# A change to a kernel

A Trainium2 kernel in Tile. Each change is traced through the code before it is run; then its result is given, and at the end why.

## The inputs

From the reference program:

~~~python
D_MODEL = 1024
BATCH = 1
SEQ = 256
DEPTH = 2
POOL_WINDOWS = (2, 4, 8, 16)
N_POOL_GROUPS = len(POOL_WINDOWS)
POOL_WIDTH = D_MODEL // 2
POOL_GROUP = POOL_WIDTH // N_POOL_GROUPS
RET_HEADS = 4
RET_QK_DIM = 64
RET_V_DIM = 128
RET_WIDTH = RET_HEADS * RET_V_DIM
RET_CHUNK = 128
ROPE_BASE = 10000.0
AB_SPLITS = (POOL_WIDTH,
             POOL_WIDTH + RET_HEADS * RET_QK_DIM,
             POOL_WIDTH + 2 * RET_HEADS * RET_QK_DIM,
             POOL_WIDTH + 2 * RET_HEADS * RET_QK_DIM + RET_WIDTH)
AB_IN = POOL_WIDTH + 2 * RET_HEADS * RET_QK_DIM + 2 * RET_WIDTH
AB_OUT_IN = POOL_WIDTH + RET_WIDTH
HGRN_HEADS = 8
HGRN_EXPAND = 128
HGRN_FDIM = HGRN_HEADS * HGRN_EXPAND
HGRN_V_DIM = D_MODEL // HGRN_HEADS
HGRN_CHUNK = 32
C_SPLITS = (HGRN_FDIM, 2 * HGRN_FDIM, 2 * HGRN_FDIM + D_MODEL)
C_IN = 2 * HGRN_FDIM + 2 * D_MODEL
PEER_HEADS = 8
PEER_NKEYS = 128
PEER_EXPERTS = PEER_NKEYS * PEER_NKEYS
PEER_KEY_DIM = 256
PEER_HALF = PEER_KEY_DIM // 2
def setup_inputs(seed=0):
    out = dict(first_inputs(seed))
    for name, value in second_inputs(seed + 1).items():
        if name != "x":
            out[name + "_2"] = value
    return out
def setup_inputs(seed=0):
    import zlib
    import numpy as np
    out = dict(_drawn_inputs(seed))
    spreads = {}
    factors = {'pool_scale': 3.306, 'ret_norm_g': 3.698, 'hgrn_norm_g': 4.118}
    for name, (base, spread) in spreads.items():
        noise = np.random.default_rng([zlib.crc32(name.encode()), seed]).standard_normal(out[name].shape)
        drawn = base * np.exp(spread * noise) if base else spread * noise
        out[name] = jnp.asarray(drawn.astype(out[name].dtype))
    for name, factor in factors.items():
        out[name] = (out[name] * factor).astype(out[name].dtype)
    return out
~~~

## The kernel

This version passes the check below. Parts that the changes do not touch are left out, as marked.

~~~python
import math
from contextlib import ExitStack, nullcontext
import numpy as np
import concourse.bass as bass
import concourse.tile as tile
from concourse import mybir
from concourse.masks import make_identity
from concourse._compat import with_exitstack
F32 = mybir.dt.float32
F32R = mybir.dt.float32r
F16 = mybir.dt.float16
U32 = mybir.dt.uint32
AF = mybir.ActivationFunctionType
ALU = mybir.AluOpType
AX = mybir.AxisListType.X
P = 128
T = 256
NT = 2
D = 1024
KT = D // P
META = 16
L = META + T
NCHUNK = 64
HEADS = 8
TOPK = 16
ALPHA = 4 ** 0.25
LN_EPS = 1e-5
EPS = 1e-6
LOWEST = -3.0e38
TG = 8
GSCALE = 1024.0
URGENT = 400
POOL_EVERY = 3
TAIL = 4
NEXT = 1
BG_TOP = 1250
BG_GATE = 1250
HALVES = slice(0, 512), slice(512, 1024)
class Kern:
    def __init__(self, ctx, tc, a):
        self.tc, self.nc, self.a = tc, tc.nc, a
        pool = lambda name, bufs, **kw: ctx.enter_context(tc.tile_pool(name=name, bufs=bufs, **kw))
        self.const = pool("const", 1)
        self.slots = pool("slots", 4)
        self.ring = pool("ring", 2)
        self.xt = pool("xt", 1)
        self.res = pool("res", 1)
        self.ohp = pool("ohp", 2)
        self.small = pool("small", 2)
        self.dram = pool("dram", 2, space=bass.MemoryType.DRAM)
        self.pacc = pool("pacc", 4, space=bass.MemoryType.PSUM)
        self.pmm = pool("pmm", 4, space=bass.MemoryType.PSUM)
        self.queue = []
        nc = self.nc
        self.ident = self.const.tile([P, P], F32, name="ident")
        make_identity(nc, self.ident)
        self.eps_ln = self.const.tile([P, 1], F32, name="eps_ln")
        nc.vector.memset(self.eps_ln, LN_EPS)
        self.eps_rms = self.const.tile([P, 1], F32, name="eps_rms")
        nc.vector.memset(self.eps_rms, EPS)
    def tables(self):
        nc = self.nc
        self.iota_exp = self.const.tile([P, P, TG], F16, name="iota_exp")
        self.iota16 = self.const.tile([P, TOPK], F32, name="iota16")
        nc.gpsimd.dma_start(out=self.iota16, in_=self.a["c_iota"][0:TOPK].partition_broadcast(P))
        ior = self.small.tile([P, P], F32, name="ior", bufs=1)
        nc.gpsimd.dma_start(out=ior, in_=self.a["c_iota"].partition_broadcast(P))
        nc.gpsimd.tensor_copy(self.iota_exp, ior.unsqueeze(2).to_broadcast([P, P, TG]))
    def mm(self):
        return self.pmm.tile([P, 512], F32, tag="mm", name="mm")
    def acc(self):
        return [self.pacc.tile([P, 512], F32, tag="acc", name="acc") for _ in range(2)]
    def slot(self):
        return Carve(self.slots.tile([P, 8192], F32, tag="slot", name="slot"))
    def xsplit_tiles(self):
        xh = self.xt.tile([P, KT, L], F32R, tag="xh", name="xh")
        xl = self.xt.tile([P, KT, L], F32R, tag="xl", name="xl")
        return xh, xl
    def tick(self):
        for g in list(self.queue):
            if next(g, self) is self:
                self.queue.remove(g)
    def drain(self):
        while self.queue:
            self.tick()
    def paced(self, work, budget):
        credit = 0.0
        while True:
            credit += budget
            with self.tc.issue_after(self.last.ins):
                while credit > 0:
                    c = next(work, self)
                    if c is self:
                        return
                    if not c:
# ... lines 96 to 98 left out
            yield
    def behind(self, ins):
        return self.tc.issue_after(ins.ins) if ins is not None else nullcontext()
    def later(self, work):
        while True:
            with self.behind(self.last), self.behind(self.last_hi), self.behind(self.last_load):
                if next(work, self) is self:
                    return
            yield
    def split(self, hi, lo, src, scale=None):
        nc = self.nc
        if scale is None:
            self.last_copy = nc.scalar.copy(hi, src)
            return nc.vector.tensor_sub(lo, src, hi)
        else:
            nc.scalar.activation(hi, src, AF.Copy, scale=scale)
            return nc.vector.scalar_tensor_tensor(lo, src, scale, hi.bitcast(F32), op0=ALU.mult, op1=ALU.subtract)
    def feed(self, plan):
        self.pool_every = 0
        def pieces():
            n = 0
            for dram, ends in plan:
                for c in range(dram.shape[0]):
                    r = self.ring.tile([P, 1024], F32, tag="raw", name="raw", bufs=4)
                    i = c - (dram.shape[0] - TAIL)
                    if ends and i >= 0:
                        if i == 0:
                            tail = self.slot().take([TAIL, 2, 1024]).bitcast(F32R)
                        hi, lo = tail[:, i, 0], tail[:, i, 1]
                    else:
                        hi = self.ring.tile([P, 1024], F32R, tag="hi", name="hi", bufs=3)
                        lo = self.ring.tile([P, 1024], F32R, tag="lo", name="lo", bufs=3)
                    self.last_load = self.nc.sync.dma_start(out=r, in_=dram[c])
                    n += 1
                    if self.pool_every and n % self.pool_every == 0:
                        self.nc.scalar.copy(hi, r)
                        self.nc.gpsimd.tensor_sub(lo, r, hi)
                    else:
                        self.last = self.split(hi, lo, r)
                        self.last_hi = self.last_copy
                    yield hi, lo
        self.pieces = pieces()
        self.ahead = []
    def look(self, n, after=None):
        with ExitStack() as st:
            if after is not None:
                st.enter_context(self.tc.issue_after(after.ins))
            while len(self.ahead) < n:
                self.ahead.append(next(self.pieces, None))
    def wsplit(self, k=None):
        self.look(3)
        t = self.ahead.pop(0)
        return t if k is None else tuple(x.rearrange("p (k n) -> p k n", k=k) for x in t)
    def to_dmajor(self, xh, xl, src, off, rows, scale_cols=None):
        nc = self.nc
        n = src.shape[-1] // P
        per = min(512 // rows, n)
        last = None
        for k0 in range(0, n, per):
            ps = self.mm()
            m = min(per, n - k0)
            for i in range(m):
                k = k0 + i
                nc.tensor.transpose(ps[:, i * rows:(i + 1) * rows], src[:, k * P:(k + 1) * P],
                                    self.ident[:rows, :rows])
            if scale_cols is None:
                v = ps[:, :m * rows].rearrange("p (k t) -> p k t", k=m)
                last = self.split(xh[:, k0:k0 + m, off:off + rows], xl[:, k0:k0 + m, off:off + rows], v)
            else:
                for i in range(m):
                    k = k0 + i
                    last = self.split(xh[:, k, off:off + rows], xl[:, k, off:off + rows],
                                      ps[:, i * rows:(i + 1) * rows], scale=scale_cols[:, k:k + 1])
        return last
    def mm3(self, out, lhs, rhs, first, last):
        (ah, al), (bh, bl) = lhs, rhs
        nc = self.nc
        nc.tensor.matmul(out, ah, bh, start=first, stop=False)
        nc.tensor.matmul(out, ah, bl, start=False, stop=False)
        return nc.tensor.matmul(out, al, bh, start=False, stop=last)
    def bcast_row(self, out, dram_row):
        self.nc.sync.dma_start(out=out, in_=dram_row.partition_broadcast(P))
    def rstd(self, out, var, eps, scale=1.0):
        nc = self.nc
        self.last_sqrt = nc.scalar.activation(out, var, AF.Sqrt, bias=eps[:out.shape[0]], scale=scale)
        nc.vector.reciprocal(out, out)
    def preload_sqrt(self):
        t = self.small.tile([P, 1], F32, name="warm")
        self.tc.keep_in_program_order(self.nc.scalar.activation(t, self.eps_ln, AF.Sqrt))
    def moments(self, src, rows=P):
        nc = self.nc
        st = self.small.tile([P, 2, 6], F32, name="st")
        for i in range(2):
            nc.vector.bn_stats(out=st[:rows, i], in_=src[:, i * 512:(i + 1) * 512])
        mv = self.small.tile([P, 2], F32, name="mv")
        nc.vector.bn_aggr(out=mv[:rows], in_=st[:rows].rearrange("p a b -> p (a b)"))
        return mv
    def scale_rows(self, y, src, tb, scale, row, op):
        nc = self.nc
        if tb:
            return nc.vector.scalar_tensor_tensor(y, src, scale, row, op0=ALU.mult, op1=op)
        nc.scalar.mul(y, src, scale)
        return nc.gpsimd.tensor_tensor(y, y, row, op=op)
    def turn(self, x, n, after):
        for tb in range(NT):
            with self.behind(after), self.behind(self.last_sqrt), self.behind(self.last_mm):
                for i, e in enumerate(HALVES):
                    last = self.to_dmajor(x[0][:, 4 * i:], x[1][:, 4 * i:], n[:, tb, e], META + tb * P, P)
        self.look(3, last)
        return last
    def layer_norm(self, h, pre, gb, x, then=None, n=None):
        nc = self.nc
        st = [self.small.tile([P, 2, 6], F32, name="st") for _ in range(NT)]
        def add(tb, i):
            hv = h[:, tb, HALVES[i]]
            nc.vector.scalar_tensor_tensor(hv, hv, ALPHA, pre[tb][i], op0=ALU.mult, op1=ALU.add)
            return nc.vector.bn_stats(out=st[tb][:, i], in_=hv)
        def scale(tb):
            mv = self.small.tile([P, 2], F32, name="mv")
            rs = self.small.tile([P, 1], F32, name="rs")
            nc.vector.bn_aggr(out=mv, in_=st[tb].rearrange("p a b -> p (a b)"))
            self.last_sqrt = nc.scalar.activation(rs, mv[:, 1:2], AF.Sqrt, bias=self.eps_ln)
            last = None
            for i, e in enumerate(HALVES):
                hv = h[:, tb, e]
                with self.behind(last if tb else None):
                    nc.vector.scalar_tensor_tensor(hv, hv, mv[:, 0:1], gb[:, 0, e], op0=ALU.subtract, op1=ALU.mult)
                if i == 0:
                    nc.vector.reciprocal(rs, rs)
                last = self.scale_rows(hv, hv, tb, rs, gb[:, 1, e], ALU.add)
            return last
        with self.tc.high_priority(URGENT):
            for i in range(2):
                add(0, i)
            scale(0)
            for i in range(2):
                first = add(1, i)
            if then:
                with self.behind(first):
                    then(0)
            last = scale(1)
            if then:
                last = then(1)
            return self.turn(x, h if n is None else n, last)
    def rms_norm(self, h, row, n, tb):
        nc = self.nc
        ss = self.small.tile([P, 2], F32, name="ss2")
        for i, e in enumerate(HALVES):
            nc.scalar.activation(n[:, tb, e], h[:, tb, e], AF.Square, accum_out=ss[:, i:i + 1])
        rs = self.small.tile([P, 1], F32, name="rs")
        nc.vector.tensor_add(rs, ss[:, 0:1], ss[:, 1:2])
        self.rstd(rs, rs, self.eps_rms, scale=1.0 / D)
        for e in HALVES:
            last = self.scale_rows(n[:, tb, e], h[:, tb, e], tb, rs, row[:, e], ALU.mult)
        return last
    def rms_scale(self, src, rows=P):
        nc = self.nc
        mv = self.moments(src, rows)
        rs = self.small.tile([P, 1], F32, name="rs")
        nc.vector.scalar_tensor_tensor(rs[:rows], mv[:rows, 0:1], mv[:rows, 0:1], mv[:rows, 1:2],
                                       op0=ALU.mult, op1=ALU.add)
        self.rstd(rs[:rows], rs[:rows], self.eps_rms)
        return rs
    def load_rows(self, w, *rows):
        t = w.take([len(rows), D])
        for i, r in enumerate(rows):
            self.bcast_row(t[:, i], r)
        return t
    def spill(self, h):
        d = self.dram.tile([P, NT, D], F32, tag="h", name="hd")
        self.nc.gpsimd.dma_start(out=d, in_=h)
        return d
    def reload(self, w, d):
        h = w.take([NT, D])
        self.nc.gpsimd.dma_start(out=h, in_=d)
        return h
    def opening(self, groups):
        n = [len(g[1]) for g in groups]
        at = [0] * len(groups)
        for part in range(3):
            for i, (out, terms) in enumerate(groups):
                for a, b, p in terms:
                    if p == part:
                        self.nc.tensor.matmul(out, a, b, start=at[i] == 0, stop=at[i] == n[i] - 1)
                        at[i] += 1
    def first_tok(self, xh, xl):
        ps = [self.mm()[:, :256] for _ in range(NT)]
        ws = [self.wsplit(4) for _ in range(2)]
        groups = []
        for tb in range(NT):
            t = slice(META + tb * P, META + (tb + 1) * P)
            terms = []
            for k in range(KT):
                hi, lo = (w[:, k % 4] for w in ws[k // 4])
                terms += [(xh[:, k, t], hi, 0), (xl[:, k, t], hi, 1), (xh[:, k, t], lo, 2)]
            groups.append((ps[tb], terms))
        self.opening(groups)
        self.tick()
        self.tick()
        return ps
    def first_dm(self, xh, xl, off):
        groups = []
        for _ in range(2):
            hi, lo = self.wsplit(KT)
            terms = []
            for k in range(KT):
                terms += [(hi[:, k], xh[:, k, off:], 0), (hi[:, k], xl[:, k, off:], 1), (lo[:, k], xh[:, k, off:], 2)]
            groups.append((self.mm()[:, :L - off], terms))
        self.opening(groups)
        self.tick()
        self.tick()
        return [g[0] for g in groups]
    def proj_tok(self, xh, xl):
        ps = [self.mm()[:, :256] for _ in range(NT)]
        for kk in range(0, KT, 4):
            hi, lo = self.wsplit(4)
            for tb in range(NT):
                t = slice(META + tb * P, META + (tb + 1) * P)
                for i in range(4):
                    k = kk + i
                    self.mm3(ps[tb], (xh[:, k, t], xl[:, k, t]), (hi[:, i], lo[:, i]), k == 0, k == KT - 1)
            self.tick()
        return ps
    def proj_dm(self, xh, xl, off):
        hi, lo = self.wsplit(KT)
        ps = self.mm()[:, :L - off]
        for k in range(KT):
            self.mm3(ps, (hi[:, k], lo[:, k]), (xh[:, k, off:], xl[:, k, off:]), k == 0, k == KT - 1)
        self.tick()
        return ps
    def out_rows(self, n, y, accs, after=lambda k: None):
        def row(yk, w, tb, m, k):
            t, e = slice(tb * P, (tb + 1) * P), slice(m * 512, (m + 1) * 512)
            return self.mm3(accs[tb][m], (yk[0][:, t], yk[1][:, t]), (w[0][:, e], w[1][:, e]), k == 0, k == n - 1)
        nxt = y(0)
        for k in range(n - TAIL):
            cur, nxt = nxt, y(k + 1)
            w = self.wsplit()
            for tb in range(NT):
                for m in range(2):
                    row(cur, w, tb, m, k)
            self.tick()
            after(k)
        ys = [nxt] + [y(k) for k in range(n - TAIL + 1, n)]
        self.look(TAIL + NEXT)
        ws = [self.ahead.pop(0) for _ in range(TAIL)]
        for tb in range(NT):
            for m in range(2):
                for i in range(TAIL):
                    self.last_mm = row(ys[i], ws[i], tb, m, n - TAIL + i)
    def peer(self, xh, xl, keys, late):
        nc = self.nc
        ks = self.slot()
        sc = self.slot()
        keysT = ks.take([HEADS, 2, P])
        nc.sync.dma_start(out=keysT, in_=keys)
        qsb = [ks.take([2, T]) for _ in range(2)]
        dec = ks.take([NT, 3, P])
        ku = ks.take([NT, 2, P]).bitcast(U32)
        it = ks.take([NT, HEADS * TOPK]).bitcast(F16).rearrange("p b (h i k) -> p b h i k", h=HEADS, i=2)
        eq = ks.take([NT, P * TOPK // 2]).bitcast(F16).rearrange("p b (s k) -> p b s k", k=TOPK)
        S = sc.take([HEADS, NT, 2, P])
        V = sc.take([NT, HEADS, 2, TOPK])
        I = sc.take([NT, HEADS, 2, TOPK]).bitcast(U32)
# ... lines 363 to 366 left out
        trs = self.res.tile([P, 4, T], F16, tag="trs", name="trs")
        def top16(vals, idx, src, wk):
            n = 340 if src.shape[-1] > P else 210
            nc.vector.max(out=vals[:, 0:8], in_=src)
            yield n
            nc.vector.max_index(out=idx[:, 0:8], in_max=vals[:, 0:8], in_values=src)
            yield n
            nc.vector.match_replace(out=wk, in_to_replace=vals[:, 0:8], in_values=src, imm_value=LOWEST)
            yield n
            nc.vector.max(out=vals[:, 8:16], in_=wk)
            yield n
            nc.vector.max_index(out=idx[:, 8:16], in_max=vals[:, 8:16], in_values=wk)
            yield n
        def abreast(gens):
            while gens:
                for g in list(gens):
                    c = next(g, self)
                    if c is self:
                        gens.remove(g)
                    else:
                        yield c
        def retrieve(h):
            yield from abreast([top16(V[:, tb, h, p], I[:, tb, h, p], S[:, h, tb, p], work[:, tb, p])
                                for tb in range(NT) for p in range(2)])
            for tb in range(NT):
                nc.vector.tensor_add(cand[:, tb], V[:, tb, h, 0].unsqueeze(2).to_broadcast([P, TOPK, TOPK]),
                                     V[:, tb, h, 1].unsqueeze(1).to_broadcast([P, TOPK, TOPK]))
                yield 340
            yield from abreast([top16(best[:, tb, h], pos[:, tb, h], cand[:, tb].rearrange("p a b -> p (a b)"),
                                      work[:, tb].rearrange("p a b -> p (a b)")) for tb in range(NT)])
        def finish(tb):
            f, kt, eqt, itt = dec[:, tb], ku[:, tb], eq[:, tb], it[:, tb]
            g = f[:, 2].rearrange("p (h k) -> p h k", h=HEADS)
            sm = self.small.tile([P, HEADS, 1], F32, tag="sm", name="sm")
            nc.vector.tensor_sub(g, best[:, tb], best[:, tb, :, 0:1].to_broadcast([P, HEADS, TOPK]))
            nc.scalar.activation(g, g, AF.Exp)
            pf = pos[:, tb].rearrange("p h k -> p (h k)")
            nc.vector.tensor_single_scalar(kt[:, 0], pf, 4, op=ALU.logical_shift_right)
            nc.vector.tensor_single_scalar(kt[:, 1], pf, TOPK - 1, op=ALU.bitwise_and)
            yield 600
            nc.vector.tensor_copy(f[:, 0:2], kt)
            nc.vector.tensor_copy(itt, I[:, tb])
            yield 500
            for p in range(2):
                e4 = eqt.rearrange("p (h s) k -> p h s k", h=HEADS)
                for i in range(2):
                    s = slice(i * 64, (i + 1) * 64)
                    nc.vector.tensor_tensor(eqt[:, s], f[:, p, s].unsqueeze(2).to_broadcast([P, 64, TOPK]),
                                            self.iota16.unsqueeze(1).to_broadcast([P, 64, TOPK]), op=ALU.is_equal)
                    yield 1150
                    hs = slice(i * 4, (i + 1) * 4)
                    nc.vector.tensor_tensor(e4[:, hs], e4[:, hs],
                                            itt[:, hs, p].unsqueeze(2).to_broadcast([P, 4, TOPK, TOPK]), op=ALU.mult)
                    yield 600
                    nc.vector.tensor_reduce(out=f[:, p, s].unsqueeze(2), in_=eqt[:, s], axis=AX, op=ALU.add)
                    yield 1150
            nc.vector.tensor_reduce(out=sm, in_=g, axis=AX, op=ALU.add)
            nc.vector.reciprocal(sm, sm)
            nc.vector.tensor_scalar_mul(sm, sm, GSCALE)
            nc.vector.tensor_mul(g, g, sm.to_broadcast([P, HEADS, TOPK]))
            yield 800
            yield 0
            ps = self.mm()
            for i in range(3):
                nc.tensor.transpose(ps[:, i * P:(i + 1) * P], f[:, i], self.ident)
            c = slice(tb * P, (tb + 1) * P)
            nc.scalar.copy(trs[:, 0:2, c], ps[:, :256].rearrange("p (i t) -> p i t", i=2))
            gt = ps[:, 256:384]
            nc.vector.tensor_copy(trs[:, 2, c], gt)
            nc.vector.tensor_sub(trs[:, 3, c], gt, trs[:, 2, c])
            yield 500
        ready = []
        def retrieval():
            for h in range(HEADS):
                while len(ready) <= h:
                    yield 0
                yield from retrieve(h)
            yield from abreast([finish(0), finish(1)])
        def similar(h, q):
            qs = qsb[h % 2]
            for i in range(2):
                nc.scalar.copy(qs[:, i], q[i])
            yield
            s = self.mm().rearrange("p (t i n) -> p t i n", t=NT, i=2)
            for tb in range(NT):
                for p in range(2):
                    nc.tensor.matmul(s[:, tb, p], qs[:, p, tb * P:(tb + 1) * P], keysT[:, h, p], start=True, stop=True)
            nc.scalar.copy(S[:, h], s)
            ready.append(h)
        def product():
            ps = self.mm().rearrange("p (i t) -> p i t", i=2)
            for i in range(2):
                hi, lo = self.wsplit(KT)
                for k in range(KT):
                    self.mm3(ps[:, i], (hi[:, k], lo[:, k]), (xh[:, k, META:], xl[:, k, META:]), k == 0, k == KT - 1)
                self.tick()
            return ps
        self.queue.append(self.paced(retrieval(), BG_TOP))
        for h in range(HEADS):
            if h == 0:
                q = self.first_dm(xh, xl, META)
            else:
                q = product()
                q = [q[:, 0], q[:, 1]]
            self.queue.append(similar(h, q))
        act = [None] * 4
        half = NCHUNK // 2
        def scores(c):
            q, j = divmod(2 * c, 32)
            if j == 0:
                act[q] = self.slot().take([32, T])
            ps = product()
            nc.scalar.activation(act[q][:, j:j + 2], ps, AF.Gelu)
        def onehots(hf, tg):
            ts = slice(tg * TG, (tg + 1) * TG)
            oh2 = self.ohp.tile([P, P, TG], F16, tag="oh2", name="oh2")
            gs = [self.ohp.tile([P, 64, TG], F16, tag=f"g{i}", name="g") for i in range(2)]
# ... lines 484 to 492 left out
        def apply(hf, ts, oh2, gs):
            G = self.mm().rearrange("p (t j) -> p t j", t=TG)
            for t in range(TG):
                for i in range(2):
                    nc.tensor.matmul(G[:, t], oh2[:, :, t], gs[i][:, :, t], start=i == 0, stop=i == 1)
            for q in range(2):
                v = act[2 * hf + q][:, :, ts].rearrange("p j t -> p t j")
                nc.vector.scalar_tensor_tensor(v, G[:, :, q * 32:(q + 1) * 32], 1.0 / GSCALE, v,
                                               op0=ALU.mult, op1=ALU.mult)
        def gates(hf):
            last = None
            for tg in range(T // TG + 1):
                cur = onehots(hf, tg) if tg < T // TG else None
                yield 1700
                if last:
                    apply(hf, *last)
                    yield 700
                last = cur
        def coef(e):
            q, j = divmod(e, 32)
            ch = self.ring.tile([P, T], F32R, tag="ch", name="ch", bufs=4)
            cl = self.ring.tile([P, T], F32R, tag="cl", name="cl", bufs=4)
            self.split(ch, cl, act[q][:, j])
            return ch, cl
        for c in range(half):
            scores(c)
        self.drain()
        self.queue.append(self.paced(gates(0), BG_GATE))
        for c in range(half, NCHUNK):
            scores(c)
        self.drain()
        self.queue.append(self.paced(gates(1), BG_GATE))
        accs = [self.acc() for _ in range(NT)]
        def after(e):
            if e == NCHUNK - 3:
                self.drain()
            if e == 40:
                self.queue.append(self.later(late(accs)))
            if e == 2 * NCHUNK - 8:
                self.preload_sqrt()
        self.out_rows(2 * NCHUNK, coef, accs, after)
        return accs
    def mixer_ab(self, xh, xl):
        nc, a = self.nc, self.a
        A, B, Y = self.slot(), self.slot(), self.slot()
# ... lines 538 to 554 left out
        def rotate(dst, ps, tb):
            hv = lambda t: t.rearrange("p (h e i) -> p h e i", h=4, e=2)
            t = tmp[:, tb]
            for e in range(2):
                nc.vector.tensor_mul(hv(t)[:, :, e], hv(ps)[:, :, 1 - e],
                                     rot[:, 1, tb, e * 32:(e + 1) * 32].unsqueeze(1).to_broadcast([P, 4, 32]))
            d = dst.rearrange("p (h i) -> p h i", h=4)
            nc.vector.tensor_mul(d, ps.rearrange("p (h i) -> p h i", h=4),
                                 rot[:, 0, tb].unsqueeze(1).to_broadcast([P, 4, 64]))
            nc.vector.tensor_add(dst, dst, t)
        def retention():
            for i in range(2):
                while len(done) <= i:
                    yield
                yield
                for hp in range(2):
                    pt = self.mm()[:64].rearrange("p (h t) -> p h t", h=2)
                    for h in range(2):
                        for tb in range(NT):
# ... lines 574 to 577 left out
            for h in range(4):
                ps = self.mm()
                nc.tensor.matmul(ps[:, :T], qT[:64, 1, h, :P], qT[:64, 0, h], start=True, stop=True)
                nc.tensor.matmul(ps[:, T:384], qT[:64, 1, h, P:], qT[:64, 0, h, P:], start=True, stop=True)
                nc.vector.tensor_mul(sc[:, h, :T], ps[:, :T], dec[:, h])
                nc.vector.tensor_mul(sc[:, h, T:], ps[:, T:384], dec[:, h, :P])
                if h == 1:
                    yield
            while len(done) < 4:
                yield
            yield
            oa = self.acc()
            for tb in range(NT):
                o = oa[tb]
                for h in range(4):
                    e = slice(h * P, (h + 1) * P)
                    if tb == 0:
                        nc.tensor.matmul(o[:, e], sc[:, h, :P], v[:, 0, e], start=True, stop=True)
                    else:
                        nc.tensor.matmul(o[:, e], sc[:, h, P:T], v[:, 0, e], start=True, stop=False)
                        nc.tensor.matmul(o[:, e], sc[:, h, T:], v[:, 1, e], start=False, stop=True)
                yield
                st = self.small.tile([P, 4, 6], F32, name="hst")
                mv = self.small.tile([P, 4, 2], F32, name="hmv")
                rs = self.small.tile([P, 4, 1], F32, name="hrs")
                for h in range(4):
                    nc.vector.bn_stats(out=st[:, h], in_=o[:, h * P:(h + 1) * P])
                for h in range(4):
                    nc.vector.bn_aggr(out=mv[:, h], in_=st[:, h])
# ... lines 607 to 645 left out
        for tb in range(NT):
            nc.vector.tensor_mul(yb[:, tb], yb[:, tb], sg[:, tb])
        def after(k):
            if k == 0:
                for tb in range(NT):
                    self.to_dmajor(yt[:, 0, 4:], yt[:, 1, 4:], yb[:, tb], tb * P, P, scale_cols=col[:, 4:])
                self.preload_sqrt()
        self.out_rows(KT, lambda k: (yt[:, 0, k], yt[:, 1, k]), accs, after)
        return accs
    def lower_bounds(self, lo_b):
        nc = self.nc
        c = self.small.tile([P, 4, KT], F32, name="lbc", bufs=1)
# ... lines 658 to 674 left out
        d = self.dram.tile([2, D], F32, tag="lb", name="lb")
# ... lines 676 to 678 left out
    def mixer_c(self, xh, xl, lo_b, w):
        nc, a = self.nc, self.a
        A, C, S = self.slot(), self.slot(), self.slot()
# ... lines 682 to 690 left out
        st = S.take([HEADS, 7, P])
# ... lines 692 to 702 left out
        stt = self.small.tile([P, NT, HEADS, 6], F32, name="cst", bufs=1)
        mv = self.small.tile([P, NT, HEADS, 2], F32, name="cmv", bufs=1)
        ss = self.small.tile([P, NT, HEADS, 1], F32, name="css", bufs=1)
# ... lines 706 to 778 left out
        def state_lane(odd):
            for hd in range(odd, HEADS, 2):
                while got["i"] <= hd // 2 or got.get("k", 0) <= 2 * (hd // 4) + 1:
                    yield
                yield from states(hd)
                yield
                got["s", odd] = hd + 1
        def attend_lane(odd):
            for hd in range(odd, HEADS, 2):
                while got["q"] <= hd or got.get(("s", hd % 2), 0) <= hd or got.get("k", 0) <= hd // 2:
                    yield
                yield from attend(hd)
# ... lines 791 to 822 left out
        def y(hd):
            e = slice(hd * P, (hd + 1) * P)
            ps = self.mm()[:, :T]
            for tb in range(NT):
                nc.vector.scalar_tensor_tensor(sg[:, tb, e], os[tb][hd // 4][:, hd % 4 * P:(hd % 4 + 1) * P], ss[:, tb, hd], sg[:, tb, e],
                                               op0=ALU.mult, op1=ALU.mult)
                nc.tensor.transpose(ps[:, tb * P:(tb + 1) * P], sg[:, tb, e], self.ident)
            self.split(yh[:, hd, META:], yl[:, hd, META:], ps, scale=col[:, hd:hd + 1])
# ... lines 831 to 835 left out
    def mixer_ssd(self, xh, xl):
        nc, a = self.nc, self.a
        H, G, W = 24, 4, 384
        A, B, C, E = self.slot(), self.slot(), self.slot(), self.slot()
# ... lines 840 to 860 left out
        row = E.take([3, H])
# ... lines 862 to 869 left out
        wdt2 = [self.ring.tile([P, T], F32R, tag=t, name=t, bufs=4)[:, :KT * H].rearrange("p (k n) -> p k n", k=KT)
# ... lines 871 to 933 left out
        def heads(t):
            return t.rearrange("p (h i) -> p h i", i=64)
        def per_head(t, n):
            return t.unsqueeze(2).to_broadcast([t.shape[0], n, 64])
        def turn(m, x):
            yield
            pt = self.mm()
            for tb in range(NT):
                nc.tensor.transpose(pt[:, tb * P:(tb + 1) * P], x[:, sl[1 + tb]], self.ident)
            nc.tensor.transpose(pt[:META, T:T + P], x[:, :META], self.ident)
            ptv = pt[:, :T].rearrange("p (b c) -> p b c", b=NT)
            if m < 4:
                e = slice(m * P, (m + 1) * P)
                nc.scalar.copy(Bt[:, 1:, e], ptv)
                nc.scalar.copy(Bt[:META, 0, e], pt[:META, T:T + P])
            else:
                e = slice((m - 8) * P, (m - 7) * P)
                nc.scalar.copy(xs[:, :, e], ptv)
                nc.scalar.copy(xsm[:META, e], pt[:META, T:T + P])
                got["x"] += 1
        def prepare(g):
# ... lines 955 to 958 left out
            for tb in range(NT):
                nc.gpsimd.tensor_mul(heads(y[:, tb, e]), heads(xs[:, tb, e]), per_head(row[:, 2, hs], 6))
            yield
            for tb in range(NT):
                nc.vector.tensor_mul(heads(xdt[:, tb, e]), heads(xs[:, tb, e]), per_head(dtm[:, 1 + tb, hs], 6))
            ps = self.mm()[:, :W]
            nc.tensor.matmul(ps, Bt[:META, 0, n], xsm[:META, e], start=True, stop=True)
            nc.scalar.copy(S0[:, e], ps)
            ps = self.mm()[:, :W]
            nc.tensor.matmul(ps, Bt[:, 1, n], xd0[:, e], start=True, stop=True)
            yield
# ... lines 970 to 973 left out
        def unit(g, tb):
# ... lines 975 to 978 left out
            nc.tensor.matmul(cb, Bd[:, g, tl], Cd[:, g, tl], start=True, stop=True)
            nc.tensor.matmul(po, Cd[:, g, tl], (S1 if tb else S0)[:, e], start=True, stop=True)
            for i in range(6):
                nc.vector.tensor_scalar_mul(am[:, tb, i], gt, av[:, 1 + tb, g * 6 + i][:, None])
            yield
            nc.vector.tensor_mul(cbm[:, tb], cb, le)
            for q in range(2):
                sg = self.mm()[:, :W].rearrange("p (i l) -> p i l", i=3)
                for i in range(3):
                    nc.tensor.matmul(sg[:, i], am[:, tb, q * 3 + i], le, start=True, stop=True)
# ... lines 989 to 1002 left out
        def prepare_lane():
            for g in range(G):
                while got["x"] < 3 * (g + 1) or not got["dt"]:
                    yield
                yield from prepare(g)
        def lane(tb):
            for g in range(G):
                while got["s"] <= g:
                    yield
                yield from unit(g, tb)
                got[f"u{tb}"] = g + 1
        rs = self.small.tile([P, NT, G, 1], F32, name="grs", bufs=1)
        mv = self.small.tile([P, NT, G, 2], F32, name="gmv", bufs=1)
        st = self.small.tile([P, NT, G, 6], F32, name="gst", bufs=1)
        def close_lane():
            for g in range(G):
# ... lines 1019 to 1021 left out
                for tb in range(NT):
                    nc.vector.tensor_mul(y[:, tb, e], y[:, tb, e], sz[:, tb, e])
                    nc.vector.bn_stats(out=st[:, tb, g], in_=y[:, tb, e])
                for tb in range(NT):
                    nc.vector.bn_aggr(out=mv[:, tb, g], in_=st[:, tb, g])
                r, m0, m1 = rs[:, :, g], mv[:, :, g, 0:1], mv[:, :, g, 1:2]
                nc.vector.tensor_mul(r, m0, m0)
# ... lines 1029 to 1033 left out
                yield
        self.queue += [self.later(steps()), prepare_lane(), lane(0), lane(1), close_lane()]
        self.pool_every = POOL_EVERY
        first = self.first_dm(xh, xl, 0)
        for m in range(20):
            if m == 17:
                self.pool_every = 0
            ps = self.proj_dm(xh, xl, 0) if m > 1 else first[m]
            cv = cvr[m % 2]
            nc.scalar.activation(cv, ps, AF.Identity, scale=cw[:, m, 3:4], bias=cw[:, m, 4:5])
            for j in range(1, 4):
                nc.vector.scalar_tensor_tensor(cv[:, j:], ps[:, :L - j], cw[:, m, 3 - j:4 - j], cv[:, j:],
                                               op0=ALU.mult, op1=ALU.add)
            x = Cd[:, m - 4] if 4 <= m < 8 else Bd[:, m] if m < 4 else xst[m % 2]
            nc.scalar.activation(x, cv, AF.Silu)
            if m < 4 or m >= 8:
                self.queue.insert(0, turn(m, x))
        for j in range(4):
            nc.scalar.copy(scx[:, j], self.proj_dm(xh, xl, 0))
# ... lines 1053 to 1071 left out
        for tb in range(NT):
            self.to_dmajor(yh, yl, y[:, tb, :D], META + tb * P, P, scale_cols=col)
        self.drain()
        yt = self.slot().take([2, KT, T]).bitcast(F32R)
        def after(k):
            if k == 0:
                for tb in range(NT):
                    self.to_dmajor(yt[:, 0], yt[:, 1], y[:, tb, D:], tb * P, P, scale_cols=col[:, 8:])
                for j in range(4):
                    self.split(yt[:, 0, 4 + j], yt[:, 1, 4 + j], scx[:, j, META:])
                self.preload_sqrt()
        self.out_rows(2 * KT, lambda k: (yh[:, k, META:], yl[:, k, META:]) if k < KT else (yt[:, 0, k - KT], yt[:, 1, k - KT]),
                      accs, after)
        return accs
class Carve:
    def __init__(self, t):
        self.t, self.at = t, 0
    def take(self, shape):
        n = math.prod(shape)
        assert self.at + n <= 8192, (self.at, n)
        v = self.t[:, self.at:self.at + n]
        self.at += n
        if len(shape) == 1:
            return v
        names = "abcd"[:len(shape)]
        pat = f"p ({' '.join(names)}) -> p {' '.join(names)}"
        return v.rearrange(pat, **dict(zip(names, shape)))
def cols_k(w):
    n = w.shape[1] // P
    return np.ascontiguousarray(w.reshape(KT, P, n, P).transpose(2, 1, 0, 3)).reshape(n, P, D)
def halves_k(w):
    n = w.shape[1] // 256
    return np.ascontiguousarray(w.reshape(2, 4, P, n, 256).transpose(3, 0, 2, 1, 4)).reshape(2 * n, P, D)
def rows_k(w):
    return np.ascontiguousarray(w).reshape(-1, P, D)
def keys_t(k):
    return np.ascontiguousarray(k.transpose(3, 0, 1, 2))
def shape_constants():
# ... lines 1110 to 1112 left out
    inv = f32(1.0) / (f32(10000.0) ** np.linspace(0.0, 1.0, 32, dtype=f32))
    ang = t.astype(f32)[:, None] * inv[None, :].astype(f32)
    cos, sin = np.cos(ang).astype(f32), np.sin(ang).astype(f32)
    rot = np.stack([np.concatenate([cos, cos], 1), np.concatenate([-sin, sin], 1)])
    lg = np.log1p(-np.exp2(-5.0 - np.arange(4.0)))
    diff = t[None, :] - i[:, None]
    dec = np.where(diff[:, None] >= 0, 0.125 * np.exp(lg[None, :, None] * np.maximum(diff[:, None], 0)), 0.0)
    band = []
    for w in (2, 4, 8, 16):
        s, u = t[:, None], t[None, :]
        m = np.where((u >= s) & (u - s < w), 1.0 / np.minimum(u + 1, w), 0.0) - (u == s)
        band.append(np.concatenate([m[:P], m[P:, P:]], axis=1))
    same = i[:, None] // 32 == i[None, :] // 32
    le, gt = i[:, None] <= i[None, :], i[:, None] > i[None, :]
    return {
        "c_iota": i.astype(f32),
# ... lines 1129 to 1132 left out
        "c_bgt": (same & gt).astype(f32),
        "c_cm": (i[:, None] // 32 == np.arange(4)[None, :]).astype(f32),
        "c_tri": np.stack([le, gt], axis=1).astype(f32),
    }
def columns(x):
    return np.ascontiguousarray(x.reshape(-1, P).T)
def layouts(i):
# ... lines 1140 to 1143 left out
    w = i["w_in_2"][0]
    z, xbc, dt, sc = np.split(w, [1536, 4096, 4120], axis=1)
    scb, scc, scx = np.split(sc, 3, axis=1)
    cw, cb = i["conv_ssd_w_2"][0], i["conv_ssd_b_2"][0]
    order = cat([np.arange(1536, 2560), np.arange(1536)])
    cw = cat([cw, cb[None]])[:, order]
    out = dict(shape_constants())
    out.update(
# ... lines 1152 to 1175 left out
    tabs = [(i["peer_w_q"][l], i["peer_sub_keys"][l], i["peer_u"][l], i["peer_v"][l]) for l in range(2)]
    tabs.append((i["w_q_2"][0], i["sub_keys_2"][0], i["expert_u_2"][0], i["expert_v_2"][0]))
    for l, (wq, keys, u, v) in enumerate(tabs):
        out[f"wq{l}"], out[f"keys{l}"] = cols_k(wq), keys_t(keys)
        out[f"ut{l}"], out[f"vt{l}"] = cols_k(u.T), rows_k(v)
    return out
PLAN = ("ab_in ab_out wq0 ut0 vt0 c_fi c_q c_g c_out wq1 ut1 vt1 ssd_in ssd_z ssd_out wq2 ut2 vt2").split()
ENDS = ("ab_out", "vt0", "c_out", "vt1", "ssd_out", "vt2")
@with_exitstack
def build(ctx, tc, a, out):
    nc = tc.nc
    K = Kern(ctx, tc, a)
    w = K.slot()
    h = w.take([NT, D])
    for tb in range(NT):
# ... lines 1191 to 1193 left out
    x = K.xsplit_tiles()
    K.to_dmajor(*x, h[:, 0], META, P)
    K.feed([(a[n], n in ENDS) for n in PLAN])
    with K.behind(K.last_copy):
        K.look(2)
    K.to_dmajor(*x, h[:, 1], META + P, P)
    K.tables()
    gb = w.take([2, D])
    def rows():
        for _ in range(10):
            yield
        for i, n in enumerate(("ln_g", "ln_b")):
            K.bcast_row(gb[:, i], a[n][0, 0])
    K.queue.append(K.later(rows()))
    pre = K.mixer_ab(*x)
    x = K.xsplit_tiles()
    K.layer_norm(h, pre, gb, x)
    hd = K.spill(h)
    kept = {}
    def before_c(accs):
        w = kept["w"] = K.slot()
        kept["gb"] = K.load_rows(w, a["ln_g"][0, 1], a["ln_b"][0, 1])
        kept["lb"] = w.take([2, D])
        kept["h"] = K.reload(w, hd)
        yield from K.lower_bounds(kept["lb"])
    pre = K.peer(*x, a["keys0"], before_c)
    w, h = kept["w"], kept["h"]
    x = K.xsplit_tiles()
    K.layer_norm(h, pre, kept["gb"], x)
    pre = K.mixer_c(*x, kept["lb"], w)
    gb = kept["gb"]
    for i, n in enumerate(("ln_g", "ln_b")):
        K.bcast_row(gb[:, i], a[n][1, 0])
    x = K.xsplit_tiles()
    K.layer_norm(h, pre, gb, x)
    hd = K.spill(h)
    def before_ssd(accs):
        w = kept["w"] = K.slot()
        kept["gb"] = K.load_rows(w, a["ln_g"][1, 1], a["ln_b"][1, 1])
        row = kept["row"] = K.load_rows(w, a["g_mix_2"][0])
        mt = kept["n"] = w.take([NT, D])
        mt = mt[:, 0]
        mT = kept["mT"] = w.take([KT, META])
        nc.scalar.dma_start(out=mt[:META], in_=a["meta"])
        kept["h"] = K.reload(w, hd)
        yield
        yield
        rs = K.rms_scale(mt[:META], META)
        nc.vector.scalar_tensor_tensor(mt[:META], mt[:META], rs[:META], row[:META, 0], op0=ALU.mult, op1=ALU.mult)
        yield
        ps = K.mm()
        for k in range(KT):
            nc.tensor.transpose(ps[:, k * META:(k + 1) * META], mt[:META, k * P:(k + 1) * P], K.ident[:META, :META])
        nc.scalar.copy(mT, ps[:, :KT * META].rearrange("p (k t) -> p k t", k=KT))
    pre = K.peer(*x, a["keys1"], before_ssd)
    h = kept["h"]
    x = K.xsplit_tiles()
    n = kept["n"]
    last = K.layer_norm(h, pre, kept["gb"], x, then=lambda tb: K.rms_norm(h, kept["row"][:, 0], n, tb), n=n)
    with K.behind(last), K.behind(K.last_copy):
        K.split(x[0][:, :, :META], x[1][:, :, :META], kept["mT"])
    hd = K.spill(h)
    pre = K.mixer_ssd(*x)
    w = K.slot()
    row = K.load_rows(w, a["g_ffn_2"][0])
    h = K.reload(w, hd)
    n = w.take([NT, D])
    x = K.xsplit_tiles()
    with tc.high_priority(URGENT):
        for tb in range(NT):
            for i, e in enumerate(HALVES):
                nc.vector.tensor_add(h[:, tb, e], h[:, tb, e], pre[tb][i])
            last = K.rms_norm(h, row[:, 0], n, tb)
        K.turn(x, n, last)
    hd = K.spill(h)
    def before_end(accs):
        w = kept["w"] = K.slot()
        kept["row"] = K.load_rows(w, a["g_final_2"])
        kept["h"] = K.reload(w, hd)
        yield
    pre = K.peer(*x, a["keys2"], before_end)
    h, row = kept["h"], kept["row"]
    n = kept["w"].take([NT, D])
    for tb in range(NT):
        for i, e in enumerate(HALVES):
            nc.vector.tensor_add(h[:, tb, e], h[:, tb, e], pre[tb][i])
        K.rms_norm(h, row[:, 0], n, tb)
        for e in HALVES:
            nc.sync.dma_start(out=out[tb * P:(tb + 1) * P, e], in_=n[:, tb, e])
def kernel(**inputs):
    import concourse.bacc as bacc
    from concourse.bass_utils import run_bass_kernel_spmd
    nc = bacc.Bacc("TRN2", target_bir_lowering=False, num_devices=1)
    arrays = layouts(inputs)
    a = {k: nc.dram_tensor(k, v.shape, mybir.dt.from_np(v.dtype), kind="ExternalInput").ap()
         for k, v in arrays.items()}
    out = nc.dram_tensor("out", (T, D), F32, kind="ExternalOutput").ap()
    with tile.TileContext(nc) as tc:
        build(tc, a, out)
    r = run_bass_kernel_spmd(nc, [arrays], core_ids=[0])
    return np.asarray(r.results[0]["out"]).reshape(1, T, D)
~~~

## The check

Each version is built for the chip and then run in the instruction-level simulator with its race detector on. The run must end, and the outputs must be finite and agree with the reference within bounds. A version can fail by a data race, a semaphore race, a deadlock, NaN or inf, wrong values, a read of memory that it has not written, or a refusal by the build. The simulator fills memory that was never written with NaN and refuses most reads of bytes that still belong to an earlier tile. Tile gives a tile its slot at its first write; tiles of one tag take their slots in the order in which the code first writes them, while other ready work may be reordered; a deadlock over slots is found when the kernel is built.

## Change 1, to the kernel above

~~~diff
--- before.py
+++ after.py
@@ -32,7 +32,7 @@
 URGENT = 400
 POOL_EVERY = 3
 TAIL = 4
-NEXT = 1
+NEXT = 2
 BG_TOP = 1250
 BG_GATE = 1250
 HALVES = slice(0, 512), slice(512, 1024)
@@ -50,7 +50,7 @@
         self.dram = pool("dram", 2, space=bass.MemoryType.DRAM)
         self.pacc = pool("pacc", 4, space=bass.MemoryType.PSUM)
         self.pmm = pool("pmm", 4, space=bass.MemoryType.PSUM)
-        self.queue = []
+        self.queue, self.pending = [], []
         nc = self.nc
         self.ident = self.const.tile([P, P], F32, name="ident")
         make_identity(nc, self.ident)
@@ -199,14 +199,21 @@
             return nc.vector.scalar_tensor_tensor(y, src, scale, row, op0=ALU.mult, op1=op)
         nc.scalar.mul(y, src, scale)
         return nc.gpsimd.tensor_tensor(y, y, row, op=op)
-    def turn(self, x, n, after):
-        for tb in range(NT):
-            with self.behind(after), self.behind(self.last_sqrt), self.behind(self.last_mm):
-                for i, e in enumerate(HALVES):
-                    last = self.to_dmajor(x[0][:, 4 * i:], x[1][:, 4 * i:], n[:, tb, e], META + tb * P, P)
-        self.look(3, last)
-        return last
-    def layer_norm(self, h, pre, gb, x, then=None, n=None):
+    def turn(self, x, n, after, then=lambda: None):
+        def half(tb, i):
+            with self.tc.high_priority(URGENT), ExitStack() as st:
+                for ins in (after, self.last_sqrt, self.last_mm):
+                    st.enter_context(self.behind(ins))
+                return self.to_dmajor(x[0][:, 4 * i:], x[1][:, 4 * i:], n[:, tb, HALVES[i]], META + tb * P, P)
+        def finish():
+            last = half(1, 1)
+            with self.behind(last), self.behind(self.last_copy):
+                then()
+            self.look(1, last)
+        half(0, 0)
+        half(0, 1)
+        self.pending = [lambda: half(1, 0), finish]
+    def layer_norm(self, h, pre, gb, x, then=None, n=None, end=lambda: None):
         nc = self.nc
         st = [self.small.tile([P, 2, 6], F32, name="st") for _ in range(NT)]
         def add(tb, i):
@@ -239,7 +246,7 @@
             last = scale(1)
             if then:
                 last = then(1)
-            return self.turn(x, h if n is None else n, last)
+            self.turn(x, h if n is None else n, last, end)
     def rms_norm(self, h, row, n, tb):
         nc = self.nc
         ss = self.small.tile([P, 2], F32, name="ss2")
@@ -272,42 +279,52 @@
         h = w.take([NT, D])
         self.nc.gpsimd.dma_start(out=h, in_=d)
         return h
-    def opening(self, groups):
-        n = [len(g[1]) for g in groups]
-        at = [0] * len(groups)
-        for part in range(3):
-            for i, (out, terms) in enumerate(groups):
-                for a, b, p in terms:
-                    if p == part:
-                        self.nc.tensor.matmul(out, a, b, start=at[i] == 0, stop=at[i] == n[i] - 1)
-                        at[i] += 1
+    def take(self, n):
+        self.look(n)
+        return [self.ahead.pop(0) for _ in range(n)]
     def first_tok(self, xh, xl):
         ps = [self.mm()[:, :256] for _ in range(NT)]
-        ws = [self.wsplit(4) for _ in range(2)]
-        groups = []
-        for tb in range(NT):
+        ws = [tuple(t.rearrange("p (k n) -> p k n", k=4) for t in w) for w in self.take(2)]
+        def part(tb, i, ks=range(KT)):
             t = slice(META + tb * P, META + (tb + 1) * P)
-            terms = []
-            for k in range(KT):
-                hi, lo = (w[:, k % 4] for w in ws[k // 4])
-                terms += [(xh[:, k, t], hi, 0), (xl[:, k, t], hi, 1), (xh[:, k, t], lo, 2)]
-            groups.append((ps[tb], terms))
-        self.opening(groups)
+            for k in ks:
+                self.nc.tensor.matmul(ps[tb], (xh, xl, xh)[i][:, k, t], ws[k // 4][i // 2][:, k % 4],
+                                      start=i == 0 and k == 0, stop=i == 2 and k == KT - 1)
+        with self.tc.high_priority(URGENT):
+            part(0, 0)
+            self.step()
+            part(1, 0, range(4))
+            self.step()
+            part(1, 0, range(4, KT))
+        for i in (1, 2):
+            for tb in range(NT):
+                part(tb, i)
         self.tick()
         self.tick()
         return ps
     def first_dm(self, xh, xl, off):
-        groups = []
-        for _ in range(2):
-            hi, lo = self.wsplit(KT)
-            terms = []
-            for k in range(KT):
-                terms += [(hi[:, k], xh[:, k, off:], 0), (hi[:, k], xl[:, k, off:], 1), (lo[:, k], xh[:, k, off:], 2)]
-            groups.append((self.mm()[:, :L - off], terms))
-        self.opening(groups)
+        ps = [self.mm()[:, :L - off] for _ in range(2)]
+        ws = [tuple(t.rearrange("p (k n) -> p k n", k=KT) for t in w) for w in self.take(2)]
+        def part(j, i, ks=range(KT)):
+            for k in ks:
+                self.nc.tensor.matmul(ps[j], ws[j][i // 2][:, k], (xh, xl, xh)[i][:, k, off:],
+                                      start=i == 0 and k == 0, stop=i == 2 and k == KT - 1)
+        with self.tc.high_priority(URGENT):
+            self.step()
+            part(0, 0, range(4))
+            self.step()
+            part(1, 0, range(4))
+            for j in range(2):
+                part(j, 0, range(4, KT))
+        for i in (1, 2):
+            for j in range(2):
+                part(j, i)
         self.tick()
         self.tick()
-        return [g[0] for g in groups]
+        return ps
+    def step(self):
+        if self.pending:
+            self.pending.pop(0)()
     def proj_tok(self, xh, xl):
         ps = [self.mm()[:, :256] for _ in range(NT)]
         for kk in range(0, KT, 4):
@@ -1249,9 +1266,8 @@
     h = kept["h"]
     x = K.xsplit_tiles()
     n = kept["n"]
-    last = K.layer_norm(h, pre, kept["gb"], x, then=lambda tb: K.rms_norm(h, kept["row"][:, 0], n, tb), n=n)
-    with K.behind(last), K.behind(K.last_copy):
-        K.split(x[0][:, :, :META], x[1][:, :, :META], kept["mT"])
+    K.layer_norm(h, pre, kept["gb"], x, then=lambda tb: K.rms_norm(h, kept["row"][:, 0], n, tb), n=n,
+                 end=lambda: K.split(x[0][:, :, :META], x[1][:, :, :META], kept["mT"]))
     hd = K.spill(h)
     pre = K.mixer_ssd(*x)
     w = K.slot()
~~~

### Trace

1. Hunks in order.
- `NEXT = 1` becomes 2: `out_rows` runs `look(TAIL + NEXT)`, so six pieces and two left over; tags "raw" (4 bufs), "hi" and "lo" (3 each), and the tail slot.
- `self.pending` starts as an empty list beside `self.queue`.
- `turn` emits `half(0, 0)` and `half(0, 1)` and stores two callables, `half(1, 0)` and `finish`; touches xh/xl columns 16..271, PSUM tag "mm", and reads of h or n.
- `layer_norm` gains `end` and hands it to `turn`.
- `opening` goes, `take(n)` comes; `first_tok` and `first_dm` are rewritten with `self.step()` between matmul parts.
- `build`: the split of `kept["mT"]` into xh/xl columns 0..15 moves into `end`, which `finish` calls.

2. Piece supply. With NEXT = 2, `out_rows` pops four tail pieces and leaves two in `ahead`. Do three "hi" buffers suffice? `take(2)` calls `look(2)`, which adds nothing when two are there, and pops both. `finish` then runs `look(1)`, which loads a third. That is three live hi/lo tiles against `bufs=3`. The tail pieces live in a slot, not in the ring, so they do not count. At the end of the plan `next(self.pieces, None)` gives None and nothing uses it.

3. PSUM "mm" with 4 banks. Each half has 4 blocks of 128 rows, and `per = min(512 // 128, 4)` is 4, so one bank per half. First writes in `first_dm`: half(0,0), half(0,1), half(1,0), ps[0], half(1,1), ps[1]. The two ps tiles stay live while each half's bank is released by its split. half(1,1) takes a bank freed by an earlier half, and no half waits on a ps tile. No cycle arises here.

4. Slots. After the first `layer_norm`, `peer` takes `ks` and `sc` and issues the keysT DMA before the two pending halves are emitted. Could `ks` wait for the slot that holds h, while the readers of h wait for `ks`? The halves read h, the identity and a bank, and order behind `after`, `last_sqrt` and `last_mm`. None of these needs `ks`. The slots of the finished mixer are released by reads already emitted. Nothing printed closes a cycle.

5. Accumulation flags in `first_dm`. `start=i == 0 and k == 0` holds once per j, and `stop` once, at i = 2, k = 7. ps[0] and ps[1] are separate tiles, so separate banks; the Trainium skill's PSUM page says that a `first_mm` matmul clears bits over its whole 2 KiB bank in the quadrants written, and here neither group shares a bank with the other. Per j the order is k 0..3, then 4..7, then i = 1, 2: 24 terms, as before.

6. `first_tok`: part(0,0) reads columns 16..143 for k 0..7, all written by half(0,0) (k 0..3) and half(0,1) (k 4..7). Then `step` emits half(1,0), and part(1,0,range(4)) reads columns 144..271, k 0..3, which it wrote. The second `step` runs `finish`, which emits half(1,1), before k 4..7 are read. Every read has its write in front. Whether `mixer_c` reaches this call before any other use of xh lies in left-out lines.

7. `first_dm` with off = META, as in `peer`. First `step`: half(1,0). part(0,0,range(4)) reads `xh[:, 0..3, 16:]`, covered by half(0,0) and half(1,0). Second `step`: half(1,1) and `end`, a no-op there. k 4..7 follow, and parts i = 1, 2 read xl and xh after everything. The order closes for all three `peer` calls.

8. `first_dm` with off = 0. `mixer_ssd` calls `self.first_dm(xh, xl, 0)`, so the moving operand is `xh[:, k, 0:]`, 272 columns, including the meta columns 0..15. Who writes those? Only `K.split(x[0][:, :, :META], x[1][:, :, :META], kept["mT"])`, which is now `end`. It runs as `then()` inside `finish`, the second entry of `pending`.

9. That call by hand. `pending` = [half(1,0), finish]. First `self.step()` pops half(1,0), which writes columns 144..271 for k 0..3 at offset `META + P`. Next, `part(0, 0, range(4))` emits four matmuls reading `xh[:, 0..3, 0:272]`. Columns 16..271 of these blocks are written; columns 0..15 are not, for any of the four. Only then does the second `self.step()` run `finish`: half(1,1), then the split of mT. part(1,0,range(4)) and later parts come after it and are covered.

10. Could an earlier call have run `finish`? `step` is a new method, and its only callers in the change are `first_tok` and `first_dm`. Between `K.layer_norm(...)` and `first_dm` in `mixer_ssd` stand `K.spill(h)` and set-up lines, partly left out, which the diff does not alter and so cannot call the new method. The queue entry `self.later(steps())` names a local generator, and it is ticked only at the end of `first_dm`.

11. Could dependency tracking save it? Tile orders accesses as the code writes them. A read emitted before the only write of its bytes gets no wait on that write; the split becomes a later writer that must wait for the matmuls. The priority settings do not reverse that.

12. What lies in those bytes? `x = K.xsplit_tiles()` makes a fresh tile of tag "xh" in a pool with `bufs=1`. The printed writes into earlier tiles of that tag start at META. So the columns are either never written (NaN fill) or bytes of an earlier tile. For ps[0] the read also poisons columns 0..15, and later accumulation cannot remove it. In the version before, the split stood in front of `mixer_ssd`, so the read was covered.

13. Weighing. The slots, banks, ring and flags close. The one fault is certain on every schedule: the first four matmuls of `mixer_ssd` read xh columns 0..15 before their only write. NaN values would follow from it, but the read itself comes first. The forecast is a refusal or report of a read of memory not written in that tile.

Verdict before the run: it reads memory that it has not written, or goes out of bounds (chance of passing: 4 in 100).

### Result

The version read memory that it had not written, or went out of bounds.

~~~text
RuntimeError: Attempt to read data for sbuf tensor xh_21480 (id: 2781) accessed memory that's partially uninitialized
~~~

## Trying a fix

Steps 8 and 9 found this fault: the message's tensor `xh_21480` is the `xh` tile whose columns 0..15 the first four matmuls read before `finish` splits `kept["mT"]`. A repair needs that split inside the first pending callable, behind `half(1, 0)`.

~~~diff
--- before.py
+++ after.py
@@ -206,12 +206,13 @@
                     st.enter_context(self.behind(ins))
                 return self.to_dmajor(x[0][:, 4 * i:], x[1][:, 4 * i:], n[:, tb, HALVES[i]], META + tb * P, P)
-        def finish():
-            last = half(1, 1)
+        def begin():
+            last = half(1, 0)
             with self.behind(last), self.behind(self.last_copy):
                 then()
-            self.look(1, last)
+        def finish():
+            self.look(1, half(1, 1))
         half(0, 0)
         half(0, 1)
-        self.pending = [lambda: half(1, 0), finish]
+        self.pending = [begin, finish]
     def layer_norm(self, h, pre, gb, x, then=None, n=None, end=lambda: None):
         nc = self.nc
~~~

The first `step` of `first_dm` now writes columns 0..15 of all eight blocks before any matmul reads them; `half(1, 1)` still precedes k 4..7. The split adds no tile or bank, and its order edges point backwards. The other calls have an empty `end`. A second fault could hide behind the first: `mixer_ssd` takes four slots while the pending halves still read `n` and `mT`, and its set-up is partly left out. That risk is modest. Chance of passing: 85 in 100.

The patched version passed the check.

The pass confirms that the moved split cures the fault, and that slot, bank and order risks did not arise; the patched version was not run on a chip. The deferral survives: both `half(1, 0)` and `half(1, 1)` stay pending. The first four matmuls now also wait for the meta split, as they must. The try says that a repair needs the split behind `half(1, 0)`, which is too strict: the two write different columns, so by the code calling `then()` in front of `half(1, 0)` would serve too (not run). It also says that the pending halves read `mT`; they read `n`, and the split in `begin` reads `mT`. The forecast's slot risk touched left-out lines and said so.

## Why change 1 failed

The rule is Tile's: a read traced before the write of its bytes is not ordered after that write. Before the change, `build` traced the split of `kept["mT"]` in front of `K.mixer_ssd(*x)`, which protected these reads. A chip would be harmed too: by the code, the matmuls would multiply whatever bytes stood there into `ps[0]` (not run).

The trace in hindsight. The forecast was right. Step 9 decided it, by running the two entries of `pending` against `part(0, 0, range(4))`; step 8 found the only printed writer of the meta columns. Step 10 says the queue "is ticked only at the end of `first_dm`", which is false: `proj_dm` and `out_rows` also call `self.tick()`. The finding does not need it, since those calls come later. Steps 6 and 10 touch left-out lines of `mixer_c` and `mixer_ssd` and say so. The pass of the patched version, which keeps `NEXT = 2` and the `take(2)` scheme, bears out steps 2 to 4 for the simulator.

To carry over. When a write is moved into a deferred callback that runs between pieces of its consumer, list for each consumer piece the columns it reads under every offset the callers pass, and check that the callback holding their write has run before it.
